# A change to a kernel

A Trainium2 kernel in raw Bass. Each change is traced through the code before it is run; then its result is given, and at the end why.

## The inputs

From the reference program:

~~~python
D_MODEL = 1024
BATCH = 1
SEQ = 512
DEPTH = 2
GRID_W = 64
CTX_LEN = 256
EPS = 1e-6
ADA_SCALE = 0.5
HEAD_DIM = 128
BLOCK = 128
A_Q_HEADS = 8
A_KV_HEADS = 2
A_REP = A_Q_HEADS // A_KV_HEADS
WINDOW = 128
B_Q_HEADS = 8
B_KV_HEADS = 2
B_REP = B_Q_HEADS // B_KV_HEADS
ROPE_THETA = 10000.0
A_Q = A_Q_HEADS * HEAD_DIM
A_KV = A_KV_HEADS * HEAD_DIM
B_Q = B_Q_HEADS * HEAD_DIM
B_KV = B_KV_HEADS * HEAD_DIM
ATTN_SPLITS = [A_Q, A_KV, A_KV, A_Q, B_Q, B_KV, B_KV, B_Q]
ATTN_IN = sum(ATTN_SPLITS)
ATTN_WIDTH = A_Q + B_Q
D_INNER = 2 * D_MODEL
SSM_HEAD_DIM = 64
SSM_HEADS = D_INNER // SSM_HEAD_DIM
SSM_GROUPS = 8
D_STATE = 128
D_CONV = 3
SSM_CHUNK = 128
CONV_DIM = D_INNER + 2 * SSM_GROUPS * D_STATE
SSM_SPLITS = [D_INNER, CONV_DIM, 2 * SSM_HEADS]
SSM_IN = sum(SSM_SPLITS)
kernel_name = "hybrid_ctx_prefix_attn_ssd_backbone"
_drawn_inputs = setup_inputs
def setup_inputs(seed: int = 0) -> dict:
    key = jax.random.key(seed)
    ks = jax.random.split(key, 24)
    na = (DEPTH + 1) // 2
    ns = DEPTH // 2
    nrm = lambda k, shape, scale: jax.random.normal(k, shape, jnp.float32) * scale
    dt0 = jnp.exp(jax.random.uniform(ks[16], (ns, 2, SSM_HEADS), jnp.float32, math.log(1e-3), math.log(1e-1)))
    return {
        "x": nrm(ks[0], (BATCH, SEQ, D_MODEL), 1.0),
        "c": nrm(ks[1], (BATCH, D_MODEL), 1.0),
        "ctx": nrm(ks[2], (BATCH, CTX_LEN, D_MODEL), 1.0),
        "c_ctx": nrm(ks[3], (D_MODEL,), 1.0),
        "w_ada": nrm(ks[4], (DEPTH, D_MODEL, 3 * D_MODEL), ADA_SCALE * D_MODEL ** -0.5),
        "b_ada": nrm(ks[5], (DEPTH, 3 * D_MODEL), 0.01),
        "norm_pre": 1.0 + nrm(ks[6], (DEPTH, D_MODEL), 0.05),
        "norm_post": 1.0 + nrm(ks[7], (DEPTH, D_MODEL), 0.05),
        "attn_w_in": nrm(ks[8], (na, D_MODEL, ATTN_IN), D_MODEL ** -0.5),
        "attn_w_out": nrm(ks[9], (na, ATTN_WIDTH, D_MODEL), ATTN_WIDTH ** -0.5),
        "attn_sink": nrm(ks[10], (na, A_Q_HEADS), 0.5),
        "attn_q_norm": 1.0 + nrm(ks[11], (na, HEAD_DIM), 0.05),
        "attn_k_norm": 1.0 + nrm(ks[12], (na, HEAD_DIM), 0.05),
        "ssm_w_in": nrm(ks[13], (ns, D_MODEL, SSM_IN), D_MODEL ** -0.5),
        "ssm_conv_w": nrm(ks[14], (ns, D_CONV, CONV_DIM), D_CONV ** -0.5),
        "ssm_conv_b": nrm(ks[15], (ns, CONV_DIM), 0.01),
        "ssm_dt_bias": dt0 + jnp.log(-jnp.expm1(-dt0)),
        "ssm_a_log": jnp.log(jax.random.uniform(ks[17], (ns, 2, SSM_HEADS), jnp.float32, 1.0, 16.0)),
        "ssm_d": 1.0 + nrm(ks[18], (ns, SSM_HEADS), 0.1),
        "ssm_norm": 1.0 + nrm(ks[19], (ns, D_INNER), 0.05),
        "ssm_w_out": nrm(ks[20], (ns, D_INNER, D_MODEL), D_INNER ** -0.5),
    }
def setup_inputs(seed=0):
    import zlib
    import numpy as np
    out = dict(_drawn_inputs(seed))
    spreads = {}
    factors = {'b_ada': 2.812,
     'norm_post': 2.793,
     'attn_sink': 8.0,
     'attn_q_norm': 8.0,
     'attn_k_norm': 8.0,
     'ssm_conv_b': 8.0,
     'ssm_d': 4.044,
     'ssm_norm': 4.054}
    for name, (base, spread) in spreads.items():
        noise = np.random.default_rng([zlib.crc32(name.encode()), seed]).standard_normal(out[name].shape)
        drawn = base * np.exp(spread * noise) if base else spread * noise
        out[name] = __import__('jax').numpy.asarray(drawn.astype(out[name].dtype))
    for name, factor in factors.items():
        out[name] = (out[name] * factor).astype(out[name].dtype)
    return out
~~~

## The kernel

This version passes the check below. Parts that the changes do not touch are left out, as marked.

~~~python
import concourse.bass as bass
from concourse import mybir
from contextlib import ExitStack
P = 128
D_MODEL, SEQ, CTX = 1024, 512, 256
TOK = CTX + SEQ
TT = TOK // P
CT = CTX // P
KT = D_MODEL // P
EPS = 1e-6
HEADS = 16
GROUPS = 4
SCALE = P ** -0.5
NR = 4
ADA = 3 * KT
ADA_EARLY = 2 * KT
MASKED = -float(2 ** 100)
SSM_GROUPS = 8
SSM_HEADS = 32
GH = SSM_HEADS // SSM_GROUPS
HD = 64
GW = GH * HD
LT = SEQ // P
DIRS = 2
def column_places():
    at, where = 0, {}
# ... lines 27 to 38 left out
def build(nc, io):
    f32, f32r = mybir.dt.float32, mybir.dt.float32r
    ALU, ACT, AX = mybir.AluOpType, mybir.ActivationFunctionType, mybir.AxisListType
    PE_, V_, A_, G_ = nc.tensor, nc.vector, nc.scalar, nc.gpsimd
    ds = bass.ds
    keep = ExitStack()
    def sbuf(stack, name, shape, dt=f32):
        return stack.enter_context(nc.sbuf_tensor(name, shape, dt))
    def psum(name, shape):
        return keep.enter_context(nc.psum_tensor(name, shape, f32))
    def sem(name):
        return keep.enter_context(nc.semaphore(name))
    def f(ap):
        return ap.bitcast(f32)
    wraw = sbuf(keep, "wraw", [P, NR, KT, P])
    whi = sbuf(keep, "whi", [P, 2, KT, P], f32r)
    wlo = sbuf(keep, "wlo", [P, 2, KT, P], f32r)
    cols = sbuf(keep, "cols", [P, NCOLS])
    ident = sbuf(keep, "ident", [P, P])
    identr = sbuf(keep, "identr", [P, P], f32r)
    ones = sbuf(keep, "ones", [P, P])
    mod = sbuf(keep, "mod", [P, 2 * ADA, 2])
# ... lines 61 to 74 left out
    psT = psum("psT", [P, 1024])
# ... lines 76 to 78 left out
    crow = sbuf(ph, "crow", [P, 2, D_MODEL])
    hhi = sbuf(ph, "hhi", [P, KT, TOK], f32r)
    hlo = sbuf(ph, "hlo", [P, KT, TOK], f32r)
    with ExitStack() as s:
        X0 = sbuf(s, "X0", [P, TT, D_MODEL])
        HS0 = sbuf(s, "HS0", [P, 2, TOK])
# ... lines 85 to 101 stand in the diff
        T2 = sbuf(s, "T2", [P, SEQ])
# ... lines 103 to 114 left out
        vq = sbuf(s, "vq", [P, TT])
# ... lines 116 to 121 stand in the diff
    with ExitStack() as s:
        Yparts = sbuf(s, "Yparts", [P, HEADS, 2, TOK], f32r)
        Yhi, Ylo = Yparts[:, :, 0, :], Yparts[:, :, 1, :]
        Yraw = X1[:, :, :].rearrange("p t d -> p (t d)")[:, 2 * D_MODEL:2 * D_MODEL + 2 * TOK].rearrange(
# ... lines 126 to 138 left out
    at = 0
# ... lines 140 to 145 left out
    with ExitStack() as s:
        rows1 = sbuf(s, "rows1", [P, NROWS - 8])
        TAB = sbuf(s, "TAB", [P, TAB_ROWS, 2 * SSM_HEADS])
        GP = sbuf(s, "GP", [P, TAB_ROWS, DIRS, GH])
# ... lines 150 to 157 stand in the diff
        convh = sbuf(s, "convh", [P, 4 * 32])
# ... lines 159 to 189 left out
    X2 = sbuf(ph, "X2", [P, TT, D_MODEL])
# ... lines 191 to 195 left out
        grow1 = sbuf(s, "grow1", [P, D_MODEL])
# ... lines 197 to 202 left out
    s_weight_hi, s_weight_lo, s_weight_used = sem("weight_hi"), sem("weight_lo"), sem("weight_used")
    s_shift_tile_done, s_shift_columns = sem("shift_tile_done"), sem("shift_columns")
    s_modulation_sum, s_silu_rows = sem("modulation_sum"), sem("silu_rows")
# ... lines 206 to 209 left out
    s_x_normed = sem("x_normed")
# ... lines 211 to 217 stand in the diff
    s_scores, s_score_max, s_neg_max, s_probs, s_sink_exp = sem("scores"), sem("score_max"), sem("neg_max"), sem("probs"), sem("sink_exp")
# ... lines 219 to 225 left out
    s_gate_columns, s_gate_diag, s_gate_rows_out = sem("gate_columns"), sem("gate_diag"), sem("gate_rows_out")
    s_residual, s_out_stored = sem("residual"), sem("out_stored")
    s_x_reloaded = sem("x_reloaded")
# ... lines 229 to 233 left out
    NW_KV = 2 * GROUPS
    W_HEAD0 = NW_KV
# ... lines 236 to 239 left out
    def gate_sums(n):
        return EARLY_SUMS + (2 * n if n <= KT else KT + n)
# ... lines 242 to 245 left out
    W_DT = W_OUT0 + 2 * KT
    W_SSM = W_DT + 1
    W_OUT1 = W_SSM + 6 * SSM_GROUPS
    USES_SSM = [n + 2 * KT // NR for n in USES_OUT0]
    TRI_STEPS = 11
    Q_OUT1 = W_OUT1 - W_SSM
    USES_OUT1 = [n + Q_OUT1 // 3 for n in USES_SSM[:3]] + [USES_SSM[3] + 1]
# ... lines 253 to 258 stand in the diff
        return (QR[:], SG[:, 1, :])[g % 2]
# ... lines 260 to 269 left out
    s_dt_step, s_dt_projected, s_rows_loaded, s_triangles = sem("dt_step"), sem("dt_projected"), sem("rows_loaded"), sem("triangles")
    s_a_split, s_running_sums = sem("a_split"), sem("running_sums")
    s_dt_evacuated = sem("dt_evacuated")
# ... lines 273 to 279 stand in the diff
    s_x_weighted, s_x_weighted_hi, s_x_weighted_lo = sem("x_weighted"), sem("x_weighted_hi"), sem("x_weighted_lo")
# ... lines 281 to 284 left out
    s_y_chunk, s_y_off_scaled, s_y_diag_d, s_y_off_sum, s_y_sum = sem("y_chunk"), sem("y_off_scaled"), sem("y_diag_d"), sem("y_off_sum"), sem("y_sum")
# ... lines 286 to 292 stand in the diff
    s_dt_correction, s_group_norm_columns = sem("dt_correction"), sem("group_norm_columns")
    dt_x, dt_nx, dt_e, dt_u, dt_l, dt_a = (
        x1flat[:, UEND + i * TT * 2 * SSM_HEADS:UEND + (i + 1) * TT * 2 * SSM_HEADS].rearrange(
# ... lines 296 to 303 left out
    def _(sp):
        sp.dma_start(csilu[:], io["cvec"]).then_inc(s_small_loaded, 16)
        sp.dma_start(cols[:], io["cols"]).then_inc(s_small_loaded, 16)
        for v in range(2):
            sp.dma_start(crow[:, v], io["crow"][v].partition_broadcast(P)).then_inc(s_small_loaded, 16)
# ... lines 309 to 334 stand in the diff
            sp.dma_start(gate_raw(n), io["w_ada_late"][n].rearrange("p a b -> p (a b)")).then_inc(s_ada_tile_loaded[n % 2], 16)
# ... lines 336 to 342 stand in the diff
        for n in range(4 * GROUPS - 6, LATE_GATES):
# ... lines 344 to 350 stand in the diff
        def head_loads(j):
            for c in range(2):
                sp.wait_ge(s_weight_lo, W_HEAD0 + 2 * (j - 1) + c + 1)
                sp.dma_start(wraw[:, c], io["w_in"][NW_KV + 2 * j + c]).then_inc(s_raw_weights_loaded[c], 16)
# ... lines 355 to 410 left out
        def out1_load(c):
# ... lines 412 to 415 left out
            else:
                sp.wait_ge(s_weight_lo, W_OUT1 + c - NR + 1)
            sp.dma_start(wraw[:, c % NR], io["w_out1"][c]).then_inc(s_raw_weights_loaded[c % NR], 16)
        for c in range(NR):
            out1_load(c)
# ... lines 421 to 427 stand in the diff
            sp.wait_ge(s_residual, 2 * TT + 2 * t + 2)
            sp.dma_start(io["out"][t], X2[:, t, :]).then_inc(s_out_stored, 16)
        sp.wait_ge(s_out_stored, 16 * LT)
    def window(b, banded):
        if b < CT:
            lo = hi = 0
        elif banded:
            lo, hi = max(0, b - CT - 1), min(LT, b - CT + 2)
        else:
            lo, hi = 0, LT
        return lo, hi, SEQ - (hi - lo) * P
    def due(s, light, heavy):
        for hs in range(GROUPS):
# ... lines 441 to 454 left out
    def free_hi_lo(eng, w, par, tile):
        if isinstance(w, int) and w < 2:
            return
        if isinstance(w, int) and W_DT + 2 > w >= W_OUT0 + 2:
            chunk_done(eng, 0, w - 2 - W_OUT0)
        else:
            eng.wait_ge((s_q_lat_proj, s_g_lat_proj)[par], tile)
    @block.scalar
    def _(act):
# ... lines 464 to 471 stand in the diff
        for t in range(TT):
            act.wait_ge(s_x_loaded[t // 2], 32)
            A_.activation((hhi, hlo)[t % 2][:, t - t % 2:t - t % 2 + 2, 0:512], X0[:, t, :].rearrange("p (a b) -> p a b", a=2),
                          ACT.Square, accum_out=ssq[:, 0, t:t + 1]).then_inc(s_sum_of_squares, 1)
# ... lines 476 to 483 left out
        def h_scaled(k):
# ... lines 485 to 490 left out
            A_.activation(HS0[:, k % 2, 0:CTX], ps[:, 0:CTX], ACT.Identity, bias=mod[:, k, 1:2],
                          scale=gain[:, 0, k, 1:2])
            A_.activation(HS0[:, k % 2, CTX:TOK], ps[:, CTX:TOK], ACT.Identity, bias=mod[:, k, 0:1],
                          scale=gain[:, 0, k, 0:1]).then_inc(s_h_scaled, 1)
        for k in range(4):
            act.wait_ge(s_shift_tile_done, 2 * (k // 2) + 2)
# ... lines 497 to 502 stand in the diff
        for k in range(2, KT):
            h_scaled(k)
        def row_of(e):
            return key_row(e) if isinstance(e, int) and e < GROUPS else QR[:]
        def q_ctx(e, norm, scale):
# ... lines 508 to 516 stand in the diff
        def q_lat(e, norm, scale):
            act.wait_ge(s_q_lat_proj, e + 1)
# ... lines 519 to 521 left out
        def q_hi(e, par):
            act.wait_ge(s_rope_step, e + 1)
            A_.activation(Qhi[:, par, :], QR[:], ACT.Copy).then_inc(s_q_hi, 1)
# ... lines 525 to 527 left out
        def gate_lat(e):
            act.wait_ge(s_g_lat_proj, e + 1)
            A_.activation(TH[:, CTX:TOK], psL[1][:, :], ACT.Tanh, scale=0.5).then_inc(s_tanh_lat, 1)
        def key_hi(g):
            if g >= 2:
# ... lines 533 to 545 stand in the diff
            A_.activation(TH[:, 0:CTX], ctx_bank(g, 1), ACT.Copy).then_inc(s_tanh_ctx, 1)
            act.wait_ge(s_g_lat_proj, g + 1)
            A_.activation(TH[:, CTX:TOK], psL[1][:, :], ACT.Copy).then_inc(s_tanh_lat, 1)
# ... lines 549 to 565 stand in the diff
# ... lines 566 to 663 left out
        H2_ = 2 * SSM_HEADS
# ... lines 665 to 722 left out
        for i in range(4):
# ... lines 724 to 730 left out
# ... lines 731 to 736 stand in the diff
        def y_norm(g, c):
            act.wait_ge(s_y_rstd, LT * g + c + 1)
            A_.activation(ynm[:], yg, ACT.Copy, scale=yrs[:, 0:1]).then_inc(s_y_normed, 1)
        def y_out(g, c):
# ... lines 741 to 744 left out
            for i in range(2):
                last = A_.activation(YT[:, i, c * P:(c + 1) * P], psV[:, i * P:(i + 1) * P], ACT.Copy,
                                     scale=gnorm[:, i:i + 1])
# ... lines 748 to 852 left out
        for nh in range(2):
            for c in range(KT):
# ... lines 855 to 857 left out
                if nh == 0:
                    for k in (2 * c, 2 * c + 1):
# ... lines 860 to 862 left out
                        A_.activation(Y1hi[:, k, :], Y1raw[:, k % 2, :], ACT.Copy).then_inc(s_y_hi, 1)
                        if 1 <= k < HEADS - 1:
# ... lines 865 to 871 stand in the diff
# ... lines 872 to 874 left out
    def _(dve):
        dve.wait_ge(s_silu_c_step, 1)
        V_.scalar_tensor_tensor(csilu[:], cth[:], 1.0, csilu[:], ALU.add, ALU.mult).then_inc(s_silu_c_step, 1)
        dve.wait_ge(s_silu_rows, 1)
        V_.scalar_tensor_tensor(crow[:], junk0[:], 1.0, crow[:], ALU.add, ALU.mult).then_inc(s_silu_rows, 1)
        V_.tensor_scalar(scale1[:], col("b_ada", KT, KT), 1.0, None, ALU.add).then_inc(s_silu_rows, 1)
        dve.wait_ge(s_silu_rows, 3)
        def tile_sum(n, tile, v, to, junk):
            bufs = junk.shape[1]
            if n >= bufs:
                dve.wait_ge(s_modulation_sum, n - bufs + 1)
            V_.tensor_tensor_reduce(out=junk[:, n % bufs], in0=tile, in1=crow[:, v, :], scale=0.5,
                                    scalar=0.0, op0=ALU.mult, op1=ALU.add, accum_out=to).then_inc(s_modulation_sum, 1)
        def early_sums(k):
            dve.wait_ge(s_ada_tile_loaded[k], 32)
            n = 2 * k
            for v in range(2):
                tile_sum(n + v, ada[:, 2 * k + 1].rearrange("p a b -> p (a b)"), v, mod[:, KT + k, v:v + 1], junk0)
            dve.wait_ge(s_modulation_sum, n + 2)
            V_.scalar_tensor_tensor(gain[:, 0, k, :], mod[:, KT + k, :], scale1[:, k:k + 1], col("pre", k).broadcast_to([P, 2]),
                                    ALU.add, ALU.mult).then_inc(s_gain_columns, 1)
        def h_split(k):
            dve.wait_ge(s_h_scaled, k + 1)
            V_.tensor_copy(hhi[:, k, :], HS0[:, k % 2, :]).then_inc(s_h_hi, 1)
# ... lines 899 to 906 stand in the diff
        dve.wait_ge(s_sum_of_squares, TT)
        V_.tensor_scalar(vvar[:, 0, 0:TT], ssq[:, 0, 0:TT], 1.0 / D_MODEL, EPS, ALU.mult, ALU.add).then_inc(s_variance, 1)
# ... lines 909 to 912 left out
        weight_lo(1, 1, 1)
        early_sums(6)
        h_split(1)
# ... lines 916 to 921 stand in the diff
            x = (key_row(e) if isinstance(e, int) and e < GROUPS else QR[:])[:, CTX:TOK]
            V_.tensor_tensor(T1[:], x, costab[:], ALU.mult).then_inc(s_rope_cos_part, 1)
            V_.tensor_tensor(T2[0:H2, :], x[H2:P, :], sintab[H2:P, :], ALU.mult)
# ... lines 925 to 943 left out
        V_.tensor_scalar(nsink[:], rowt[:], -1.0, None, ALU.mult).then_inc(s_late_modulation_columns, 1)
        def gate_tile(n):
            dve.wait_ge(s_ada_tile_loaded[n % 2], 32 + 16 * (n // 2 + 1))
            at = ADA_EARLY + n if n < KT else ADA + 2 * KT + n - KT
            for v in range(2 if n < KT else 1):
                tile_sum(gate_sums(n) + v, gate_raw(n), v, mod[:, at, v:v + 1], junkm)
        def key_normed(g):
            dve.wait_ge(s_k_rstd_rows, g - 1)
# ... lines 952 to 970 stand in the diff
            V_.tensor_tensor(Vlo[:, :, vals], psT[:, 0:TOK].rearrange("p (t d) -> p t d", t=TT),
                             f(Vhi[:, :, vals]), ALU.subtract).then_inc(s_v_lo, 1)
            if g >= 2:
                dve.wait_ge(s_qk_rstd, g - 1)
# ... lines 975 to 993 stand in the diff
        V_.tensor_tensor(mod[:, ADA_EARLY:ADA, :], mod[:, ADA_EARLY:ADA, :], bcast2(col("b_ada", ADA_EARLY, KT), KT), ALU.add)
        V_.tensor_tensor(mod[:, ADA + 2 * KT:2 * ADA, 0:1], mod[:, ADA + 2 * KT:2 * ADA, 0:1],
                         col("b_ada", ADA + 2 * KT, KT).unsqueeze(2), ALU.add).then_inc(s_late_modulation_columns, 1)
        def head_tile(r, hs, v):
# ... lines 998 to 1003 left out
            V_.tensor_tensor_reduce(out=junkm[:, 0], in0=wraw[:, 2 + hs % 2].rearrange("p a b -> p (a b)"), in1=crow[:, v, :],
                                    scale=0.5, scalar=0.0, op0=ALU.mult, op1=ALU.add,
# ... lines 1006 to 1151 left out
        H2_ = 2 * SSM_HEADS
# ... lines 1153 to 1206 left out
        for i in range(4):
            if 0 < i < 3:
# ... lines 1209 to 1214 stand in the diff
        def by_head(ap, n):
# ... lines 1216 to 1225 left out
        def cb_times(g, c):
            dve.wait_ge(s_decays_summed, LT * g + c + 1)
            dve.wait_ge(s_cb_done, LT * g + c + 1)
            V_.tensor_tensor(by_head(Mf[:], P), by_head(Wm[:], P),
                             ybank[1][:, 0:P].unsqueeze(1).broadcast_to([P, GH, P]), ALU.mult).then_inc(s_cb_decayed, 1)
# ... lines 1231 to 1243 stand in the diff
            V_.tensor_tensor(btlo[:], psT[:, 0:TOK].rearrange("p (t d) -> p t d", t=TT), f(bthi[:]), ALU.subtract).then_inc(s_b_tokens_lo, 1)
            weighted_lo(g, 0)
            weighted_lo(g, 1)
# ... lines 1247 to 1252 stand in the diff
            for i in range(STEPS):
# ... lines 1254 to 1267 left out
                if i == 0:
# ... lines 1269 to 1280 stand in the diff
            for c in range(LT):
# ... lines 1282 to 1303 left out
                if c == 0 and not last:
# ... lines 1305 to 1318 stand in the diff
        for k in range(HEADS):
            dve.wait_ge(s_y_hi, HEADS + k + 1)
            V_.tensor_tensor(Y1lo[:, k, :], Y1raw[:, k % 2, :], f(Y1hi[:, k, :]), ALU.subtract).then_inc(s_y_lo, 1)
            if k == 7:
# ... lines 1323 to 1330 stand in the diff
            if t < LT - 1:
                out_variance(1, t + 1)
            out_added(1, t, X2, Yo1)
    @block.gpsimd
    def _(pool):
# ... lines 1336 to 1340 left out
        G_.affine_select(out=ident[:], in_=ident[:], compare_op=ALU.not_equal, fill=1.0, base=0,
                         pattern=[[-1, P]], channel_multiplier=1).then_inc(s_constants_made, 1)
# ... lines 1343 to 1346 left out
        def weight_lo(w, par, slot):
            pool.wait_ge(s_weight_hi, w + 1)
            G_.tensor_tensor(wlo[:, par], wraw[:, slot], f(whi[:, par]), ALU.subtract).then_inc(s_weight_lo, 1)
# ... lines 1350 to 1385 left out
        H2_ = 2 * SSM_HEADS
# ... lines 1387 to 1394 left out
        for d in range(DIRS):
            sign = 1 - 2 * d
            for base, fill, dst in ((ones[:], 0.0, trir[:, d, :]), (None, MASKED, negr[:, d, :])):
# ... lines 1398 to 1402 left out
                pool.wait_ge(s_triangles, n)
                G_.affine_select(out=tri, in_=base, compare_op=ALU.is_ge, fill=fill, base=0, pattern=[[sign, P]],
                                 channel_multiplier=-sign).then_inc(s_triangles, 1)
# ... lines 1406 to 1411 stand in the diff
            return ap.rearrange("p (h x) -> p h x", x=n)
# ... lines 1413 to 1452 stand in the diff
            G_.tensor_tensor(by_head(xD[:, c % 2], HD), by_head(xt[:, CT + c, :], HD), per_head(GP[:, R_D, 0, :], HD),
# ... lines 1454 to 1473 left out
    def _(pe):
        def mm3(out, a_hi, a_lo, b_hi, b_lo, start, stop):
            PE_.matmul(out, a_hi, b_hi, start=start, stop=False, skip_group_check=True)
            PE_.matmul(out, a_hi, b_lo, start=False, stop=False, skip_group_check=True)
# ... lines 1478 to 1490 stand in the diff
                    last.then_inc(done, 1)
        def ctx_bank_free(e, kind):
            early = isinstance(e, int) and e <= GROUPS
# ... lines 1494 to 1502 left out
        def lat_bank_free(e, kind):
# ... lines 1504 to 1506 left out
            elif isinstance(e, int) and e <= GROUPS:
                if e:
                    pe.wait_ge(s_tanh_lat, e)
# ... lines 1510 to 1517 stand in the diff
            project(e, kind, 0, 0, 3 * KT, w, (s_q_ctx_proj, s_g_ctx_proj)[kind])
            lat_bank_free(e, kind)
            project(e, kind, 1, 0, 3 * KT, w, (s_q_lat_proj, s_g_lat_proj)[kind])
# ... lines 1521 to 1587 left out
        def scores(r, s):
            n = SLOTS * r + s
# ... lines 1590 to 1596 stand in the diff
            qh, ql = Qhi[:, hs % 2, q], Qlo[:, hs % 2, q]
            if hi > lo:
                keys = slice(CTX + lo * P, CTX + hi * P)
                i = b - CT
                mm3(psS[:, a:SEQ], qh, ql, Khi[:, hs, keys], Klo[:, hs, keys], True, not banded)
                if banded and i >= 1:
                    PE_.matmul(psS[:, a:a + P], identr[:], maskr[:, 0, :], start=False, stop=i == LT - 1,
                               skip_group_check=True)
                if banded and i < LT - 1:
                    PE_.matmul(psS[:, SEQ - P:SEQ], identr[:], maskr[:, 1, :], start=False, stop=True,
                               skip_group_check=True)
# ... lines 1608 to 1737 left out
        H2_ = 2 * SSM_HEADS
# ... lines 1739 to 1766 left out
        def running_sums():
# ... lines 1768 to 1774 left out
            PE_.matmul(psS[:, 0:TT * H2_], onesr[:], ahi[:].rearrange("p t h -> p (t h)"), start=True, stop=False,
                       skip_group_check=True)
            PE_.matmul(psS[:, 0:TT * H2_], onesr[:], alo[:].rearrange("p t h -> p (t h)"), start=False, stop=True,
                       skip_group_check=True).then_inc(s_running_sums, 1)
        for i in range(4):
            for part in range(2):
                if i == 3 and part == 0:
                    continue
                tile_start(0, i, part, W_SSM + i, True)
                if i == 1 and part == 1:
                    pe.wait_ge(s_running_sums, 2)
# ... lines 1786 to 1791 stand in the diff
# ... lines 1792 to 1808 left out
            def next_part(p):
                if last_group:
                    return
                i, part = ((0, 0), (0, 1), (1, 0), (1, 1), (2, 0), (2, 1), (3, 1))[p // 2]
                if p % 2 == 0:
                    tile_start(G, i, part, W_SSM + 6 + 6 * g + i, False)
                project1(G, i, part, 12 * (p % 2), 12 * (p % 2) + 12, (1, 0, 1, 0)[i])
# ... lines 1816 to 1822 stand in the diff
                    bank = psT[:, d * 512:(d + 1) * 512]
# ... lines 1824 to 1832 stand in the diff
                mm3(ybank[1][:, 0:P], bfhi[:, 0, q], bflo[:, 0, q], bfhi[:, 1, q], bflo[:, 1, q], True,
                    True).then_inc(s_cb_done, 1)
            tile_ready(W_SSM + 4 + 6 * g)
# ... lines 1836 to 1923 left out
def kernel(**inputs):
# ... lines 1925 to 1952 left out
    row = np.repeat(np.arange(SEQ // 64), 64).astype(np.float32)
# ... lines 1954 to 1990 left out
    io = {k[3:]: nc.dram_tensor(k, v.shape, f32, kind="ExternalInput").ap() for k, v in arrays.items()}
    io["out"] = nc.dram_tensor("out", (LT, P, D_MODEL), f32, kind="ExternalOutput").ap()
    io["y_spill"] = nc.dram_tensor("y_spill", (HEADS, P, TOK), f32, kind="Internal").ap()
    io["x1_spill"] = nc.dram_tensor("x1_spill", (LT, P, D_MODEL), f32, kind="Internal").ap()
    io["y1_spill"] = nc.dram_tensor("y1_spill", (SSM_GROUPS, P, 2, SEQ), f32, kind="Internal").ap()
# ... lines 1996 to 1998 left out
~~~

## The check

Each version is built for the chip and then run in the instruction-level simulator with its race detector on. The run must end, and the outputs must be finite and agree with the reference within bounds. A version can fail by a data race, a semaphore race, a deadlock, NaN or inf, wrong values, a read of memory that it has not written, or a refusal by the build. The simulator fills memory that was never written with NaN and refuses most reads of bytes that still belong to an earlier tile.

## Change 1, to the kernel above

~~~diff
--- before.py
+++ after.py
@@ -85,17 +85,11 @@
         ada = sbuf(s, "ada", [P, ADA_EARLY, KT, P])
         junk0 = sbuf(s, "junk0", [P, 2, D_MODEL])
     with ExitStack() as s:
-        rowt = sbuf(s, "rowt", [P, 8])
-        nsink = sbuf(s, "nsink", [P, 8])
-        costab = sbuf(s, "costab", [P, SEQ])
-        sintab = sbuf(s, "sintab", [P, SEQ])
         maskr = sbuf(s, "maskr", [P, 2, P], f32r)
         Khi = sbuf(s, "Khi", [P, GROUPS, TOK], f32r)
         Klo = sbuf(s, "Klo", [P, GROUPS, TOK], f32r)
         Vhi = sbuf(s, "Vhi", [P, TT, GROUPS * P], f32r)
         Vlo = sbuf(s, "Vlo", [P, TT, GROUPS * P], f32r)
-        PThi = sbuf(s, "PThi", [P, TT, 2 * P], f32r)
-        PTlo = sbuf(s, "PTlo", [P, TT, 2 * P], f32r)
         QR = sbuf(s, "QR", [P, TOK])
         SQ = sbuf(s, "SQ", [P, TOK])
         T1 = sbuf(s, "T1", [P, SEQ])
@@ -116,6 +110,12 @@
         rq = sbuf(s, "rq", [P, 2, TT])
         dgk = sbuf(s, "dgk", [P, TT, P])
         junkm = sbuf(s, "junkm", [P, 1, D_MODEL])
+        PThi = sbuf(s, "PThi", [P, TT, 2 * P], f32r)
+        PTlo = sbuf(s, "PTlo", [P, TT, 2 * P], f32r)
+        rowt = sbuf(s, "rowt", [P, 8])
+        nsink = sbuf(s, "nsink", [P, 8])
+        costab = sbuf(s, "costab", [P, SEQ])
+        sintab = sbuf(s, "sintab", [P, SEQ])
     ph.close()
     ph = ExitStack()
     X1 = sbuf(ph, "X1", [P, TT, D_MODEL])
@@ -150,8 +150,9 @@
         acu = sbuf(s, "acu", [P, TT, 2 * SSM_HEADS])
         ahi = sbuf(s, "ahi", [P, TT, 2 * SSM_HEADS], f32r)
         alo = sbuf(s, "alo", [P, TT, 2 * SSM_HEADS], f32r)
-        aghi = sbuf(s, "aghi", [P, LT, DIRS, GH], f32r)
-        aglo = sbuf(s, "aglo", [P, LT, DIRS, GH], f32r)
+        cumT = sbuf(s, "cumT", [P, SEQ], f32r)
+        eye2 = sbuf(s, "eye2", [P, 2 * SSM_HEADS])
+        gsel = sbuf(s, "gsel", [P, DIRS, GH], f32r)
         trir = sbuf(s, "trir", [P, DIRS, P], f32r)
         onesr = sbuf(s, "onesr", [P, P], f32r)
         negr = sbuf(s, "negr", [P, DIRS, P], f32r)
@@ -211,7 +212,7 @@
     s_x_transposed, s_h_scaled, s_h_hi, s_h_lo = sem("x_transposed"), sem("h_scaled"), sem("h_hi"), sem("h_lo")
     s_q_ctx_proj, s_q_lat_proj, s_g_ctx_proj, s_g_lat_proj = sem("q_ctx_proj"), sem("q_lat_proj"), sem("g_ctx_proj"), sem("g_lat_proj")
     s_rope_step = sem("rope_step")
-    s_q_hi, s_q_lo = sem("q_hi"), sem("q_lo")
+    s_q_hi, s_q_lo, s_key_hi, s_key_lo = sem("q_hi"), sem("q_lo"), sem("key_hi"), sem("key_lo")
     s_qk_square_sums, s_qk_variance, s_qk_rstd = sem("qk_square_sums"), sem("qk_variance"), sem("qk_rstd")
     s_k_rstd_diag, s_k_rstd_rows, s_k_normed = sem("k_rstd_diag"), sem("k_rstd_rows"), sem("k_normed")
     s_v_transposed, s_v_hi, s_v_lo = sem("v_transposed"), sem("v_hi"), sem("v_lo")
@@ -253,6 +254,14 @@
     BLOCKS = TT
     PAIRS = TT // 2
     SLOTS = GROUPS * BLOCKS
+    def made(w):
+        if 3 <= w < W_HEAD0 + 1:
+            return w + 2 if w % 2 else w
+        return w + 1
+    def weight_buffers(e, kind):
+        if kind == 0 and isinstance(e, int) and e < GROUPS and e % 2:
+            return tuple(b[:].rearrange("p t q -> p (t q)")[:, 0:D_MODEL].rearrange("p (a b) -> p a b", a=KT) for b in (PThi, PTlo))
+        return whi[:, kind], wlo[:, kind]
     def gate_raw(n):
         return (PR, Yst)[n % 2][:].rearrange("p a b -> p (a b)")[:, 0:D_MODEL]
     def key_row(g):
@@ -273,7 +282,8 @@
     s_tile_ctx_projected, s_tile_lat_projected = sem("tile_ctx_projected"), sem("tile_lat_projected")
     s_conv_mid_ctx, s_conv_mid_lat = sem("conv_mid_ctx"), sem("conv_mid_lat")
     s_conv_ctx, s_conv_lat, s_conv_tanh, s_conv_done = sem("conv_ctx"), sem("conv_lat"), sem("conv_tanh"), sem("conv_done")
-    s_group_columns, s_group_a = sem("group_columns"), sem("group_a")
+    s_group_columns = sem("group_columns")
+    s_sum_rows = sem("sum_rows")
     s_tokens_transposed, s_tokens_out, s_tokens_hi, s_tokens_lo = sem("tokens_transposed"), sem("tokens_out"), sem("tokens_hi"), sem("tokens_lo")
     s_bc_hi, s_bc_lo = sem("bc_hi"), sem("bc_lo")
     s_z_tanh, s_z_silu = sem("z_tanh"), sem("z_silu")
@@ -286,7 +296,7 @@
     s_x_d, s_y_gated1, s_y_squares, s_y_variance, s_y_rstd, s_y_normed = (sem("x_d"), sem("y_gated1"), sem("y_squares"), sem("y_variance"),
                                           sem("y_rstd"), sem("y_normed"))
     s_y_transposed, s_y_out, s_y1_stored = sem("y_transposed"), sem("y_out"), sem("y1_stored")
-    s_gate1_diag, s_gate1_rows, s_gate1_rows_out, s_x1_reloaded = sem("gate1_diag"), sem("gate1_rows"), sem("gate1_rows_out"), sem("x1_reloaded")
+    s_gate1_diag, s_gate1_rows = sem("gate1_diag"), sem("gate1_rows")
     s_z_weight_used, s_conv_ctx_step, s_conv_lat_step, s_b_tokens_lo, s_halved_columns = (sem("z_weight_used"), sem("conv_ctx_step"), sem("conv_lat_step"),
                                        sem("b_tokens_lo"), sem("halved_columns"))
     s_cb_done, s_y_off_done = sem("cb_done"), sem("y_off_done")
@@ -309,26 +319,31 @@
         def early_load(k):
             for n in (2 * k, 2 * k + 1):
                 sp.dma_start(ada[:, n], io["w_ada"][n]).then_inc(s_ada_tile_loaded[k], 16)
-        early_load(0)
-        early_load(1)
-        for t in range(TT):
+        def x_load(t):
             sp.dma_start(X0[:, t, :], io["xc"][t]).then_inc(s_x_loaded[t // 2], 16)
+        for k in range(3):
+            early_load(k)
+        for t in range(TT // 2):
+            x_load(t)
+        early_load(3)
+        for t in range(TT // 2, TT):
+            x_load(t)
         def w_in_load(u):
             sp.dma_start(wraw[:, u % NR], io["w_in"][u]).then_inc(s_raw_weights_loaded[u % NR], 16)
-        for k in range(2, KT):
+        for k in range(4, KT):
             early_load(k)
             if k == KT - 3:
                 w_in_load(0)
                 w_in_load(1)
         w_in_load(2)
-        w_in_load(3)
-        for u in range(NR, NR + 2):
-            sp.wait_ge(s_weight_lo, u - 3)
-            w_in_load(u)
-        sp.wait_ge(s_h_lo, KT)
         sp.dma_start(costab[:], io["cos"]).then_inc(s_tables_loaded, 16)
         sp.dma_start(sintab[:], io["sin"]).then_inc(s_tables_loaded, 16)
         sp.dma_start(rowt[:], io["rows"][ROWS["sink"][0]:ROWS["sink"][1]].partition_broadcast(P)).then_inc(s_tables_loaded, 16)
+        w_in_load(3)
+        for u in range(NR, NR + 2):
+            sp.wait_ge(s_weight_lo, made(u - NR))
+            w_in_load(u)
+        sp.wait_ge(s_h_lo, KT)
         def gate_load(n):
             if n >= 2:
                 sp.wait_ge(s_modulation_sum, gate_sums(n - 1))
@@ -336,7 +351,7 @@
         gate_load(0)
         gate_load(1)
         for u in range(NR + 2, 2 * GROUPS + 2):
-            sp.wait_ge(s_weight_lo, u - 3)
+            sp.wait_ge(s_weight_lo, made(u - NR))
             w_in_load(u)
             gate_load(2 * (u - NR) - 2)
             gate_load(2 * (u - NR) - 1)
@@ -344,7 +359,7 @@
             gate_load(n)
         def head_tile_load(j, par):
             if isinstance(j, int) and j < 2:
-                sp.wait_ge(s_weight_lo, NW_KV - 1 + j)
+                sp.wait_ge(s_weight_lo, made(NW_KV - 2 + j))
             else:
                 sp.wait_ge(s_modulation_sum, HEAD_SUMS + 2 * (j - 1))
             sp.dma_start(wraw[:, 2 + par], io["w_ada_late"][LATE_GATES + j]).then_inc(s_raw_weights_loaded[2 + par], 16)
@@ -421,7 +436,7 @@
         y1_store(SSM_GROUPS - 1)
         sp.wait_ge(s_y1_stored, 16 * SSM_GROUPS + 16)
         for t in range(LT):
-            sp.dma_start(X2[:, t, :], io["x1_spill"][t]).then_inc(s_x1_reloaded, 16)
+            sp.dma_start(X2[:, t, :], io["x1_spill"][t]).then_inc(s_x_reloaded, 16)
         for c in range(NR, 2 * KT):
             out1_load(c)
         for t in range(LT):
@@ -464,8 +479,12 @@
         def weight_hi(tile, par, slot, use):
             w = 2 * tile + par
             act.wait_ge(s_raw_weights_loaded[slot], 16 * use)
-            free_hi_lo(act, w, par, tile)
-            A_.activation(whi[:, par], wraw[:, slot], ACT.Copy).then_inc(s_weight_hi, 1)
+            if par == 0 and isinstance(tile, int) and 0 < tile <= GROUPS:
+                if tile > 1:
+                    act.wait_ge(s_q_lat_proj, tile - 1)
+            else:
+                free_hi_lo(act, w, par, tile)
+            A_.activation(weight_buffers(tile, par)[0], wraw[:, slot], ACT.Copy).then_inc(s_weight_hi, 1)
         act.wait_ge(s_small_loaded, 64)
         A_.activation(cth[:], csilu[:], ACT.Tanh, scale=0.5).then_inc(s_silu_c_step, 1)
         A_.activation(junk0[:], crow[:], ACT.Tanh, scale=0.5).then_inc(s_silu_rows, 1)
@@ -497,6 +516,7 @@
             shift_columns(k)
         h_scaled(0)
         h_scaled(1)
+        weight_hi(1, 0, 2, 1)
         for k in range(4, KT):
             act.wait_ge(s_shift_tile_done, 2 * (k // 2) + 2)
             shift_columns(k)
@@ -508,9 +528,9 @@
             act.wait_ge(s_q_ctx_proj, e + 1)
             if isinstance(e, int) and e <= GROUPS:
                 if e >= 2:
-                    act.wait_ge(s_q_lo, e - 1)
+                    act.wait_ge(s_key_lo, e - 1)
             else:
-                act.wait_ge(s_q_lo, e)
+                act.wait_ge(s_q_lo, e - GROUPS)
             if norm:
                 A_.activation(SQ[:, 0:CTX], ctx_bank(e, 0), ACT.Square)
             A_.activation(row_of(e)[:, 0:CTX], ctx_bank(e, 0), ACT.Identity, scale=scale).then_inc(s_q_ctx_evacuated, 1)
@@ -533,13 +553,14 @@
                 act.wait_ge(s_k_normed, g - 1)
             else:
                 act.wait_ge(s_rope_step, g + 1)
-            A_.activation(Khi[:, g, :], key_row(g), ACT.Copy).then_inc(s_q_hi, 1)
+            A_.activation(Khi[:, g, :], key_row(g), ACT.Copy).then_inc(s_key_hi, 1)
         for g in range(GROUPS):
             norm = g >= 2
             scale = col("k_norm") if norm else 1.0
             q_ctx(g, norm, scale)
             q_lat(g, norm, scale)
-            weight_hi(g + 1, 0, (2 * g + 2) % NR, (2 * g + 2) // NR + 1)
+            if g + 2 <= GROUPS:
+                weight_hi(g + 2, 0, (2 * g + 4) % NR, (2 * g + 4) // NR + 1)
             act.wait_ge(s_g_ctx_proj, g + 1)
             if g:
                 act.wait_ge(s_v_transposed, g)
@@ -549,17 +570,17 @@
             weight_hi(g + 1, 1, (2 * g + 3) % NR, (2 * g + 3) // NR + 1)
             if g == 3:
                 key_hi(2)
+            if g < 2:
+                key_hi(g)
             act.wait_ge(s_v_transposed, g + 1)
             A_.activation(Vhi[:, :, g * P:(g + 1) * P], psT[:, 0:TOK].rearrange("p (t d) -> p t d", t=TT),
                           ACT.Copy).then_inc(s_v_hi, 1)
-            if g < 2:
-                key_hi(g)
         q_ctx(GROUPS, False, 1.0)
         q_lat(GROUPS, False, 1.0)
+        q_hi(GROUPS, 0)
         gate_ctx(GROUPS)
         gate_lat(GROUPS)
         key_hi(3)
-        q_hi(GROUPS, 0)
         for c in range(2):
             weight_hi(W_HEAD0 // 2 + 1, c, c, USES_HEAD0 + 2)
         def attention(r, last):
@@ -731,6 +752,9 @@
             else:
                 ssm_hi(1, 2, 0)
             conv_tanh(0, i, first=i == 0)
+            if i == 1:
+                act.wait_ge(s_sum_rows, 1)
+                A_.activation(cumT[0:H2_, :], psT[0:H2_, 0:SEQ], ACT.Copy).then_inc(s_sum_rows, 1)
         def squares(g, c):
             act.wait_ge(s_y_gated1, LT * g + c + 1)
             A_.activation(y1[:, 0:GW], yg, ACT.Square, accum_out=yss[:, 0:1]).then_inc(s_y_squares, 1)
@@ -865,7 +889,7 @@
                             y1_load(k + 1)
                 if nh == 0 and c == 5:
                     act.wait_ge(s_gate1_rows, KT)
-                    A_.activation(grow1[:], psT[:, :], ACT.Copy).then_inc(s_gate1_rows_out, 1)
+                    A_.activation(grow1[:], psT[:, :], ACT.Copy).then_inc(s_gate_rows_out, 1)
             if nh == 0:
                 out1_hi(KT)
                 out1_hi(KT + 1)
@@ -899,8 +923,9 @@
             dve.wait_ge(s_h_hi, k + 1)
             V_.tensor_tensor(hlo[:, k, :], HS0[:, k % 2, :], f(hhi[:, k, :]), ALU.subtract).then_inc(s_h_lo, 1)
         def weight_lo(w, par, slot):
-            dve.wait_ge(s_weight_hi, w + 1)
-            V_.tensor_tensor(wlo[:, par], wraw[:, slot], f(whi[:, par]), ALU.subtract).then_inc(s_weight_lo, 1)
+            dve.wait_ge(s_weight_hi, made(w) if isinstance(w, int) else w + 1)
+            hi, lo = weight_buffers(w // 2 if isinstance(w, int) else w, par)
+            V_.tensor_tensor(lo, wraw[:, slot], f(hi), ALU.subtract).then_inc(s_weight_lo, 1)
         early_sums(0)
         early_sums(1)
         early_sums(2)
@@ -916,6 +941,8 @@
         early_sums(7)
         for k in range(2, KT):
             h_split(k)
+            if k == 3:
+                weight_lo(2, 0, 2)
         H2 = P // 2
         def rope(e):
             dve.wait_ge(s_q_lat_evacuated, e + 1)
@@ -952,19 +979,22 @@
             dve.wait_ge(s_rope_step, g + 1)
             V_.tensor_tensor(key_row(g), key_row(g), psT[:, 0:TOK], ALU.mult).then_inc(s_k_normed, 1)
         def key_lo(g):
-            dve.wait_ge(s_q_hi, g + 1)
-            V_.tensor_tensor(Klo[:, g, :], key_row(g), f(Khi[:, g, :]), ALU.subtract).then_inc(s_q_lo, 1)
+            dve.wait_ge(s_key_hi, g + 1)
+            V_.tensor_tensor(Klo[:, g, :], key_row(g), f(Khi[:, g, :]), ALU.subtract).then_inc(s_key_lo, 1)
         for g in range(GROUPS):
             vals = slice(g * P, (g + 1) * P)
             rope(g)
-            weight_lo(2 * g + 2, 0, (2 * g + 2) % NR)
             gate_tile(4 * g)
+            if g + 2 <= GROUPS:
+                weight_lo(2 * g + 4, 0, (2 * g + 4) % NR)
             gate_tile(4 * g + 1)
             if g == 3:
                 key_normed(2)
             weight_lo(2 * g + 3, 1, (2 * g + 3) % NR)
             if g == 3:
                 key_lo(2)
+            if g < 2:
+                key_lo(g)
             if g >= 2:
                 variance(g - 2)
             dve.wait_ge(s_v_hi, g + 1)
@@ -975,19 +1005,17 @@
                 for t in range(TT):
                     last = V_.tensor_scalar(dgk[:, t, :], ident[:], rq[:, g % 2, t:t + 1], None, ALU.mult)
                 last.then_inc(s_k_rstd_diag, 1)
-            else:
-                key_lo(g)
             gate_tile(4 * g + 2)
             gate_tile(4 * g + 3)
         def q_lo(e, par):
-            dve.wait_ge(s_q_hi, e + 1)
+            dve.wait_ge(s_q_hi, e - GROUPS + 1)
             V_.tensor_tensor(Qlo[:, par, :], QR[:], f(Qhi[:, par, :]), ALU.subtract).then_inc(s_q_lo, 1)
         rope(GROUPS)
+        q_lo(GROUPS, 0)
         key_normed(3)
         gate(GROUPS, 0, 0)
         gate(GROUPS, 0, 1)
         key_lo(3)
-        q_lo(GROUPS, 0)
         for c in range(2):
             weight_lo(W_HEAD0 + 2 + c, c, c)
         dve.wait_ge(s_modulation_sum, HEAD_SUMS)
@@ -1209,6 +1237,9 @@
                 taps_ctx(0, i)
             taps_lat(0, i)
             silu(0, i)
+            if i == 1:
+                dve.wait_ge(s_sum_rows, 2)
+                V_.tensor_tensor(cumT[H2_:2 * H2_, :], psT[0:H2_, 0:SEQ], f(cumT[0:H2_, :]), ALU.subtract).then_inc(s_sum_rows, 1)
         def variance1(g, c):
             dve.wait_ge(s_y_squares, LT * g + c + 1)
             V_.tensor_scalar(yvv[:, 0:1], yss[:, 0:1], 0.25 / GW, EPS, ALU.mult, ALU.add).then_inc(s_y_variance, 1)
@@ -1231,13 +1262,17 @@
         def cb_lo(g, c):
             dve.wait_ge(s_cb_decayed_hi, LT * g + c + 1)
             V_.tensor_tensor(Mlo[:], Mf[:], f(Mhi[:]), ALU.subtract).then_inc(s_cb_decayed_lo, 1)
+        def ssm_weight_lo(w, par, slot):
+            dve.wait_ge(s_weight_hi, w + 1)
+            V_.tensor_tensor(wlo[:, par], wraw[:, slot], f(whi[:, par]), ALU.subtract).then_inc(s_weight_lo, 1)
         def ssd(g, last):
             G = g + 1
+            w = W_SSM + 6 + 6 * g
+            dve.wait_ge(s_triangles, TRI_STEPS + 1)
             if not last:
                 group_taps(G)
+            V_.tensor_copy(gsel[:], eye2[:].rearrange("p (d h) -> p d h", d=DIRS)[:, :, ds(GH * g, GH)])
             V_.tensor_copy(GP[:], TAB[:].rearrange("p r (d h) -> p r d h", d=DIRS)[:, :, :, ds(GH * g, GH)]).then_inc(s_group_columns, 1)
-            V_.tensor_copy(aghi[:], f(ahi[:]).rearrange("p t (d h) -> p t d h", d=DIRS)[:, CT:TT, :, ds(GH * g, GH)])
-            V_.tensor_copy(aglo[:], f(alo[:]).rearrange("p t (d h) -> p t d h", d=DIRS)[:, CT:TT, :, ds(GH * g, GH)]).then_inc(s_group_a, 1)
             dve.wait_ge(s_tokens_hi, g + 1)
             V_.tensor_tensor(xtlo[:], xt[:, CT:TT, :], f(xthi[:]), ALU.subtract).then_inc(s_tokens_lo, 1)
             dve.wait_ge(s_tokens_out, 3 * g + 3)
@@ -1247,6 +1282,8 @@
             dve.wait_ge(s_bc_hi, g + 1)
             V_.tensor_tensor(bflo[:, 0, :], U[2][:, CTX:TOK], f(bfhi[:, 0, :]), ALU.subtract)
             V_.tensor_tensor(bflo[:, 1, :], U[3], f(bfhi[:, 1, :]), ALU.subtract).then_inc(s_bc_lo, 1)
+            if not last:
+                ssm_weight_lo(w, 1, 0)
             dve.wait_ge(s_z_tanh, g + 1)
             V_.scalar_tensor_tensor(sz, thz[:], 1.0, psS[:, :], ALU.add, ALU.mult).then_inc(s_z_silu, 1)
             dve.wait_ge(s_group_columns, g + 1)
@@ -1269,12 +1306,18 @@
                     decay_sum(g, 0)
                     cb_times(g, 0)
                 if i == 2:
+                    if not last:
+                        ssm_weight_lo(w + 1, 0, 1)
+                    else:
+                        for c in range(2):
+                            ssm_weight_lo(W_OUT1 + c, (W_OUT1 + c) % 2, c)
                     cb_lo(g, 0)
                 if i == 3 and not last:
                     taps_ctx(G, 0)
             if not last:
                 taps_lat(G, 0)
                 taps_ctx(G, 1)
+                ssm_weight_lo(w + 2, 1, 2)
             dve.wait_ge(s_y1_stored, 16 * g + 16)
             decay_sum(g, 1)
             V_.tensor_copy(gnorm[:], normh[:, ds(2 * g, 2)]).then_inc(s_group_norm_columns, 1)
@@ -1305,14 +1348,18 @@
                     silu(G, 0)
                 if c == 1 and not last:
                     taps_lat(G, 1)
+                    ssm_weight_lo(w + 3, 0, 0)
                 if c == 2 and not last:
                     silu(G, 1)
                     taps_ctx(G, 2)
+                if c == 3 and not last:
+                    ssm_weight_lo(w + 4, 1, 1)
             if not last:
                 taps_lat(G, 2)
                 silu(G, 2)
                 taps_lat(G, 3)
                 silu(G, 3)
+                ssm_weight_lo(w + 5, 0, 2)
         with dve.Fori(0, SSM_GROUPS - 1) as g:
             ssd(g, False)
         ssd(SSM_GROUPS - 1, True)
@@ -1323,8 +1370,8 @@
                 for j in range(KT):
                     V_.tensor_scalar(dg1[:, j, :], ident[:], gcolx[:, 1, j, 0:1], None, ALU.mult).then_inc(s_gate1_diag, 1)
         out_first_half(1, Yo1)
-        dve.wait_ge(s_gate1_rows_out, 1)
-        dve.wait_ge(s_x1_reloaded, 16 * LT)
+        dve.wait_ge(s_gate_rows_out, 3)
+        dve.wait_ge(s_x_reloaded, 16 * (TT + LT))
         out_variance(1, 0)
         for t in range(LT):
             out_scaled(1, t, Yo1, grow1[:])
@@ -1406,6 +1453,7 @@
                 pool.wait_ge(s_triangles, n + 1)
                 G_.tensor_copy(dst, tri).then_inc(s_triangles, 1)
                 n += 2
+        G_.tensor_tensor(eye2[:], ident[:, 0:H2_], ident[:, H2_:2 * H2_], ALU.add).then_inc(s_triangles, 1)
         for q in range(1, 6):
             weight_lo(W_SSM + q, (W_SSM + q) % 2, q % 3)
         def by_head(ap, n):
@@ -1413,40 +1461,23 @@
         def per_head(ap, n):
             return ap.unsqueeze(2).broadcast_to([P, ap.shape[1], n])
         def ssd(g, last):
-            w = W_SSM + 6 + 6 * g
-            G = g + 1
             pool.wait_ge(s_group_columns, g + 1)
             pool.wait_ge(s_tokens_out, 3 * g + 2)
             weighted(g, 0)
             weighted(g, 1)
-            if not last:
-                weight_lo(w, 1, 0)
             weighted(g, 2)
             weighted(g, 3)
             weighted(g, 4)
-            if not last:
-                weight_lo(w + 1, 0, 1)
-            else:
-                for c in range(2):
-                    weight_lo(W_OUT1 + c, (W_OUT1 + c) % 2, c)
             for i in range(1, STEPS):
                 state_lo(g, i)
-            if not last:
-                weight_lo(w + 2, 1, 2)
             for c in range(LT):
                 n = LT * g + c
                 if c == 0:
                     times_d(g, 0)
                 if c < LT - 1:
                     times_d(g, c + 1)
-                if c == 1 and not last:
-                    weight_lo(w + 3, 0, 0)
-                if c == 3 and not last:
-                    weight_lo(w + 4, 1, 1)
                 pool.wait_ge(s_y_variance, n + 1)
                 inv_sqrt(yrs[:, 0:1], yvv[:, 0:1], 1, s_y_rstd)
-            if not last:
-                weight_lo(w + 5, 0, 2)
         def times_d(g, c):
             if c >= 2:
                 pool.wait_ge(s_y_diag_d, LT * g + c - 1)
@@ -1478,13 +1509,13 @@
             return PE_.matmul(out, a_lo, b_hi, start=False, stop=stop, skip_group_check=True)
         pe.wait_ge(s_constants_made, 4)
         def project(e, kind, part, k0, k1, w, done):
-            par = kind
             toks = slice(0, CTX) if part == 0 else slice(CTX, TOK)
             out = ctx_bank(e, kind) if part == 0 else psL[kind][:, :]
             shared = isinstance(e, int) and e == 0 and part == 0 and kind == 1
             for i in range(k0, k1):
                 k, m = divmod(i, 3)
-                a = (whi, whi, wlo)[m][:, par, k, :]
+                hi, lo = weight_buffers(e, kind)
+                a = (hi, hi, lo)[m][:, k, :]
                 b = (hhi, hlo, hhi)[m][:, k, toks]
                 last = PE_.matmul(out, a, b, start=i == 0 and not shared, stop=i == 3 * KT - 1, skip_group_check=True)
                 if i == 3 * KT - 1:
@@ -1510,8 +1541,9 @@
             else:
                 pe.wait_ge(s_gate_lat, e - GROUPS)
         def tile_ready(w):
-            pe.wait_ge(s_weight_hi, w + 1)
-            pe.wait_ge(s_weight_lo, w + 1)
+            n = made(w) if isinstance(w, int) else w + 1
+            pe.wait_ge(s_weight_hi, n)
+            pe.wait_ge(s_weight_lo, n)
         def project_tile(e, kind, w):
             tile_ready(w)
             ctx_bank_free(e, kind)
@@ -1590,7 +1622,8 @@
             hs, b = s // BLOCKS, s % BLOCKS
             banded, (lo, hi, a) = hs < 2, window(b, hs < 2)
             if b == 0:
-                pe.wait_ge(s_q_lo, GROUPS + GROUPS * r + hs + 1)
+                pe.wait_ge(s_q_lo, GROUPS * r + hs + 1)
+                pe.wait_ge(s_key_lo, hs + 1)
             if s:
                 pe.wait_ge(s_probs, n)
             q = slice(b * P, (b + 1) * P)
@@ -1786,6 +1819,12 @@
                 project1(0, i, part, 0, 3 * KT, (W_SSM + i) % 2)
                 if i == 0 and part == 1:
                     running_sums()
+                if i == 1 and part == 1:
+                    pe.wait_ge(s_dt_step, 1)
+                    for t in range(LT):
+                        last = PE_.transpose(psT[0:H2_, t * P:(t + 1) * P], acu[:, CT + t, :], ident[:])
+                    last.then_inc(s_sum_rows, 1)
+        pe.wait_ge(s_sum_rows, 3)
         def ssd(g, last_group):
             G = g + 1
             def tokens(i):
@@ -1816,7 +1855,7 @@
             def log_decays(c):
                 if c == 0:
                     pe.wait_ge(s_b_tokens_lo, g + 1)
-                    pe.wait_ge(s_group_a, g + 1)
+                    pe.wait_ge(s_group_columns, g + 1)
                 else:
                     pe.wait_ge(s_decays, LT * g + c)
                 for d in range(DIRS):
@@ -1824,9 +1863,8 @@
                     PE_.matmul(bank, identr[:], negr[:, d, :].unsqueeze(1).broadcast_to([P, GH, P]), start=True,
                                stop=False, skip_group_check=True)
                     for h in range(GH):
-                        for m, a in enumerate((aghi, aglo)):
-                            last = PE_.matmul(bank[:, h * P:(h + 1) * P], a[:, c, d, h:h + 1].broadcast_to([P, P]),
-                                              trir[:, d, :], start=False, stop=m == 1, skip_group_check=True)
+                        last = PE_.matmul(bank[:, h * P:(h + 1) * P], gsel[:, d, h:h + 1].broadcast_to([P, P]),
+                                          cumT[:, c * P:(c + 1) * P], start=False, stop=True, skip_group_check=True)
                 last.then_inc(s_log_decays, 1)
             def cb(c):
                 q = slice(c * P, (c + 1) * P)
~~~

### Trace

1. Hunks in order:
   - The second stack moves `PThi`/`PTlo`, then the tables, behind `junkm`.
   - `aghi`/`aglo` become `cumT`, `eye2`, `gsel`.
   - `s_key_hi`/`s_key_lo` split from `s_q_hi`/`s_q_lo`; `s_sum_rows` is added; two semaphores merge into `s_gate_rows_out` and `s_x_reloaded`.
   - `made` and `weight_buffers` appear, putting odd key tiles in `PThi`/`PTlo`.
   - SP reorders loads: tables no longer wait for `s_h_lo`.
   - ACT adds `weight_hi(1, 0, 2, 1)` after `h_scaled(1)`, reorders key and query copies, and fills `cumT[0:64]` from `psT`.
   - DVE mirrors this, fills `cumT[64:128]`, and takes `ssm_weight_lo` from the pool engine.
   - Pool makes `eye2`. PE transposes `acu` and uses `gsel` against `cumT`.

2. Does `made` match the new order? ACT makes tiles 0, 1, 2, then g=0: 4, 3; g=1: 6, 5; g=2: 8, 7; g=3: 9. Positions are 0→1, 1→2, 2→3, 4→4, 3→5, 6→6, 5→7, 8→8, 7→9, 9→10. `made(3)=5`, `made(4)=4`, `made(7)=9`, `made(8)=8`, `made(9)=10` agree, and DVE issues in the same order. Closed.

3. Do the raw loads cycle? u=4 waits lo 1, u=5 lo 2, u=6 lo 3, u=7 lo 5, u=8 lo 4, u=9 lo 7. DVE in g=0 runs `gate_tile(0)`, lo of 4, `gate_tile(1)`, lo of 3. Gates 0 and 1 are issued before u=6, and gates 4, 5 follow lo 5 and need only tiles 2, 3. No cycle shows.

4. Buffer reuse: tile 2 rewrites `whi[:, 0]` after `s_q_lat_proj` 1 (tile 0 consumed); tile 3 rewrites `PThi` after 2 (tile 1 consumed); tile 4 after 3. Tile 1 has no wait at all: `if tile > 1` skips it. What held those bytes before?

5. The second stack starts at the address where the first one started. First stack bytes per partition: `X0` 6·1024·4 = 24576, `HS0` 2·768·4 = 6144, `ada` 16·8·128·4 = 65536, `junk0` 2·1024·4 = 8192; end at 104448. `PThi` must start at 104448 or beyond, because `X0`, `HS0`, `ada`, `junk0` live on while tile 1 is made.

6. Where can `PThi` start? Behind it stand `PThi`+`PTlo` 12288, `rowt`+`nsink` 64, `costab`+`sintab` 4096: 16448. Below the stack stand `wraw` 16384, `whi` 8192, `wlo` 8192, three identity/ones tiles 1536, `mod` 48·2·4 = 384, `crow` 8192, `hhi`+`hlo` 49152: 92032, before `cols` and the left-out tensors. The Trainium skill's SBUF page gives 224 KiB less 16 KiB of DMA scratch, about 208 KiB = 212992 usable. So the start of `PThi` in the stack is at most 212992 − 92032 − 16448 = 104512, less `cols` and small tensors. `cols` holds `b_ada` alone in 48 columns, 192 bytes; `gain` is at least 128 more. The start is therefore below 104448, on that limit.

7. Cross-check from below: `maskr` 1024, `Khi`/`Klo` 24576, `Vhi`/`Vlo` 24576, `QR` and `SQ` 6144, `T1`/`T2` 4096, `rq` 48, `dgk` 3072, `junkm` 4096 give 67632. The declarations of `TH`, `Qhi`, `Qlo`, `SG`, `PR`, `Yst` are left out; sizes near 3072 and five of 6144 would give about 101.4 KB plus small ones. That sits under 104448 too, with the whole fitting. The head of `PThi` would cover the tail of `junk0[:, 1]`.

8. Who touches that tail then? `tile_sum(..., junk0)` in `early_sums(6)` and `early_sums(7)` writes `junk[:, n % bufs]`, row 1 for v=1. ACT's `weight_hi(1, 0, 2, 1)` waits only `s_raw_weights_loaded[2]` 16 and its own earlier waits. `h_scaled(1)` needs DVE results for early columns; `early_sums(7)` stands after `h_split(1)`, and ACT does not await it. The raw load is issued after `early_load(7)`, but the DMA page says completion is not in issue order, and the DVE sum would be later still. So the ACT write and the DVE write to shared bytes would be unordered. The tables begin 12352 bytes after `PThi` and clear 104448 by a wide margin.

9. Key and query counts: `q_hi(GROUPS, 0)` makes `s_q_hi` 1 and `q_lo` waits `e - GROUPS + 1` = 1. `q_ctx(4)` waits `s_key_lo` 3, so key 2 has left `QR`. Scores now wait both `s_q_lo` and `s_key_lo`. Closed.

10. `cumT`: `eye2[p, j]` is 1 at p=j and p=64+j, so `gsel` against `cumT` gives hi plus lo of one head, the same on every output row, as the old product with `trir` did if `acu` holds the running sums; its writer is left out. The transpose writes `psT[0:64, 0:512]`, one bank. ACT, then DVE follow through `s_sum_rows` 1, 2, 3. DVE has one PSUM input, and both inputs start at partition 0. `gsel` completes before the `GP` copy that increments `s_group_columns`. The meaning of `s_dt_step` 1 is left out.

11. `ssm_weight_lo` on DVE shares `s_weight_lo` with pool's `weight_lo` of tiles `W_SSM + 1` to `W_SSM + 5`. Can DVE's increment for `W_SSM + 6` precede pool's for `W_SSM + 5`? It waits `s_weight_hi`, whose ACT side waits for a freed buffer; neither names pool's tile 5. PE's `tile_ready(W_SSM + 5)` would then be met by a different increment. The ordering lines of the z tiles are left out, so this stays possible, not certain.

12. Weighing: the earliest exposed access is ACT's write of `PThi` while `junk0` is still being written. It rests on the 208 KiB limit, which leaves no room for `PThi` past 104448. The shared `s_weight_lo` comes later in the run. Forecast: a data race at the new early weight tile, with the exact usable size and the left-out declarations as the uncertainty.

Verdict before the run: it fails with a data race (chance of passing: 38 in 100).

### Result

The version failed with a data race.

~~~text
RaceCondition: Single-core race (core 0)
WRITE(PThi) without proper synchronization with prior op WRITE(junk0) which is DVE instruction #41, but this WRITE is only synchronized with DVE instructions through #19.
Prior Instruction I-2104 : DVE TENSOR_TENSOR_REDUCE wait:S[modulation_sum]>=12 out=[dt.float32@junk0_set+1024:[[2048, 128], [1, 1024]], dt.float32@mod_set+29:[[96, 128], [1, 1]]] in=[dt.float32@ada_set+13312:[[16384, 128], [1, 1024]], dt.float32@crow_set+1024:[[2048, 128], [1, 1024]], 0, 0.5] isa_opcode=174 verify=True op_name=TENSOR_TENSOR_REDUCE rd1_en=True subdim=0 shape=CustomDveShape.TTSS imm2=0.0 row=1 perf_max=0 stateful=False 
Current Instruction I-512 : ACT Activation wait:S[raw_weights_loaded2]>=16 out=[dt.float32r@PThi_set:[[1536, 128], [1, 1024]]] in=[dt.float32@wraw_set+2048:[[4096, 128], [1, 1024]], 0, 1, 0] func=ActivationFunctionType.Copy  update:S[weight_hi]++1
~~~

## Trying a fix

Step 8: I-512, `weight_hi(1, 0, 2, 1)`, waits no DVE sum beyond #19; I-2104, DVE #41, writes `junk0` row 1 in `early_sums(6)`, and `early_sums(7)` rewrites it. ACT must await all `2 * KT` sums. Step 11's likely cross-engine slip also needs pool's tiles ordered before DVE's.

~~~diff
--- before.py
+++ after.py
@@ -517,4 +517,5 @@
         h_scaled(0)
         h_scaled(1)
+        act.wait_ge(s_modulation_sum, 2 * KT)
         weight_hi(1, 0, 2, 1)
         for k in range(4, KT):
@@ -1454,7 +1455,7 @@
                 G_.tensor_copy(dst, tri).then_inc(s_triangles, 1)
                 n += 2
-        G_.tensor_tensor(eye2[:], ident[:, 0:H2_], ident[:, H2_:2 * H2_], ALU.add).then_inc(s_triangles, 1)
         for q in range(1, 6):
             weight_lo(W_SSM + q, (W_SSM + q) % 2, q % 3)
+        G_.tensor_tensor(eye2[:], ident[:, 0:H2_], ident[:, H2_:2 * H2_], ALU.add).then_inc(s_triangles, 1)
         def by_head(ap, n):
             return ap.rearrange("p (h x) -> p h x", x=n)
~~~

Count 16 covers both rows' last sums, and DVE needs only `h_scaled(1)` to reach it, so no cycle shows. `eye2` behind pool's five tiles lets DVE's existing wait for `TRI_STEPS + 1` order `s_weight_lo`. The risk is a left-out ACT line making tile `W_SSM + 5` inside `ssd`, a deadlock, or another hidden race in the SSM part. Passing is more likely than not. Chance of passing: 68 in 100.

The patched version passed the check.

The run bears out the ACT wait, which cures the fault in the simulator; the patched version was not run on a chip. It gives up tile 1's overlap with the last early sums. Moving `eye2` was a guess at left-out lines, adds order not shown to be needed and was not tested alone; step 11 had called that slip possible, not likely. "DVE needs only `h_scaled(1)`" is false: DVE also waits `s_ada_tile_loaded` and, in `weight_lo(1, 1, 1)`, `s_weight_hi`.

## Why change 1 failed

The rule, from the message: writes of two engines to shared bytes must be ordered by a semaphore, scratch outputs included. Before the change key tile 1 went to `whi[:, 0]`, outside both stacks; `PThi` was likely first written in the attention, long after the early sums.

A chip would be exposed too: the Trainium skill's architecture page calls unsynchronised access by independent engines a real hazard, and a late junk write would spoil weights (not run).

The trace in hindsight. Steps 6 and 8 decided it. Step 4 is false where it says "Tile 1 has no wait at all": it waits for `s_raw_weights_loaded[2]` at 16, as step 8 states. Step 5's demand that `PThi` start at 104448 or beyond holds only without a wait for the early sums: the patch moves no tensor and passed. Step 6 says "`gain` is at least 128", but the printed lines index only `gain[:, 0]`, which gives 64; the 192 bytes of `b_ada` already bring 104512 to 104320, under 104448. Step 7 rested on guessed sizes of left-out tensors; the message confirms its overlap. Step 11 rested on left-out lines; the failing run stopped earlier, and the patched version passed with `eye2` moved.

To carry over. When a tensor of a later, address-sharing stack is first written earlier than before, work out which bytes of the earlier stack lie under it, then check that the writing engine waits for the last access to them, scratch outputs included.
